# A change to a kernel

A Trainium2 kernel in raw Bass. Each change is traced through the code before it is run; then its result is given, and at the end why.

## The inputs

From the reference program:

~~~python
D_MODEL = 1024
BATCH = 1
SEQ = 256
DEPTH = 4
N_MIXERS = 3
N_A = (DEPTH + 2) // 3
N_B = (DEPTH + 1) // 3
N_C = DEPTH // 3
N_HEADS = 16
HEAD_DIM = D_MODEL // N_HEADS
D_FF = ((8 * D_MODEL // 3 + 127) // 128) * 128
ROPE_THETA = 500000.0
ROT_DIM = HEAD_DIM // 4
Q_BLOCK = 128
EPS = 1e-6
NEG = -1e30
MOBA_BLOCK = 256
MOBA_TOPK = 3
MOBA_Q_CHUNK = 32
MLA_Q_RANK = 384
MLA_KV_RANK = 256
MLA_NOPE = 64
MLA_ROPE = 32
MLA_V = 64
MLA_IN = MLA_Q_RANK + MLA_KV_RANK + MLA_ROPE
DEPTH_2 = 2
HEAD_DIM_2 = 64
DA_HEADS = 4
DA_QK = HEAD_DIM_2
DA_V = 2 * HEAD_DIM_2
DA_WIDTH = DA_HEADS * DA_V
ROT_DIM_2 = HEAD_DIM_2 // 4
SC_WIDTH = 256
SC_GROUPS = 4
CONV_W = 3
GLA_HEADS = 4
GLA_DK = 32
GLA_DV = 64
GLA_KW = GLA_HEADS * GLA_DK
GLA_VW = GLA_HEADS * GLA_DV
GLA_GATE_RANK = 16
GLA_GATE_TEMP = 16.0
GLA_CHUNK = 64
MIX_WIDTH = DA_WIDTH + SC_WIDTH + GLA_VW
IN_WIDTH = 3088
PEER_HEADS = 8
PEER_NKEYS = 128
PEER_EXPERTS = PEER_NKEYS * PEER_NKEYS
PEER_HALF = 128
PEER_TOPK = 16
def setup_inputs(seed=0):
    out = dict(first_inputs(seed))
    for name, value in second_inputs(seed + 1).items():
        if name != "x":
            out[name + "_2"] = value
    return out
def setup_inputs(seed=0):
    import zlib
    import numpy as np
    out = dict(_drawn_inputs(seed))
    spreads = {}
    factors = {'mla_q_norm': 8.0,
     'mla_kv_norm': 5.017,
     'diff_norm_2': 4.348,
     'gla_b_gate_2': 2.971,
     'gla_norm_2': 6.99,
     'norm_ffn_2': 7.541}
    for name, (base, spread) in spreads.items():
        noise = np.random.default_rng([zlib.crc32(name.encode()), seed]).standard_normal(out[name].shape)
        drawn = base * np.exp(spread * noise) if base else spread * noise
        out[name] = __import__('jax').numpy.asarray(drawn.astype(out[name].dtype))
    for name, factor in factors.items():
        out[name] = (out[name] * factor).astype(out[name].dtype)
    return out
~~~

## The kernel

This version passes the check below. Parts that the changes do not touch are left out, as marked.

~~~python
import math
from contextlib import ExitStack
import numpy as np
import concourse.bass as bass
from concourse import mybir
F32 = mybir.dt.float32
U32 = mybir.dt.uint32
I32 = mybir.dt.int32
F32R = mybir.dt.float32r
ALU = mybir.AluOpType
ACT = mybir.ActivationFunctionType
AX = mybir.AxisListType.X
P = 128
D = 1024
TOK = 256
TT = TOK // P
KT = D // P
HEADS = 16
# ... lines 19 to 22 left out
FFN_STEPS = D_FF // FFN_STEP
# ... lines 24 to 36 left out
PK_HEADS, NKEYS, TOPK = 8, 128, 16
EXPERTS = NKEYS * NKEYS
PICKS = PK_HEADS * TOPK
GSLOTS, GCOLS = 4, 512
DSLOTS, DROWS = 2, 256
ROWSLOTS = GSLOTS * KT * GCOLS // D
# ... lines 43 to 48 stand in the diff
class Phase:
    def __init__(self, kind, i=None, j=None, which=None, gain=None, last=None):
        self.kind, self.i, self.j, self.which, self.gain, self.last = kind, i, j, which, gain, last
# ... lines 52 to 66 left out
RAISES = {
# ... lines 68 to 72 left out
    "ffn": dict(wide=2 * FFN_STEPS, wide_read=2 * FFN_STEPS, silu=2 * FFN_STEPS,
                gated=2 * FFN_STEPS, hid_hi=2 * FFN_STEPS, deep=FFN_STEPS, half_deep=1, resid=4, wide_hi=2 * FFN_STEPS,
                wide_lo=2 * FFN_STEPS, deep_hi=FFN_STEPS, deep_lo=FFN_STEPS),
# ... lines 76 to 78 left out
    "moba": dict(wide_hi=12, wide_lo=12, wide=12, wide_read=12, deep=4, half_deep=1, resid=4, rotated=1, turned=8, moved_even=4,
                 moved_odd=4, scores=HEADS, masked=HEADS, row_max=HEADS, exps=HEADS,
                 probs=HEADS, probs_T=HEADS, weights=HEADS, mixed=HEADS, mixed_read=HEADS),
    "mla": dict(wide=18, wide_read=18, deep=4, half_deep=1, resid=4, rotated=3, mean_square=1, rstd=1,
                turned=20, moved_even=10, moved_odd=10,
# ... lines 84 to 94 stand in the diff
    for i in range(DEPTH):
        phases += [Phase("norm_split", gain=("norm_ffn1", i)), Phase("ffn", which=1, i=i),
# ... lines 97 to 105 left out
    for n, ph in enumerate(phases):
        ph.n = n
        ph.at = dict(total)
        for name, count in RAISES[ph.kind].items():
            total[name] = total.get(name, 0) + count
    return phases
def build(nc, A, out, stop=None):
    phases = plan()[:stop]
    ctx = ExitStack()
    with ctx:
        def sb(name, shape, dt=F32):
            return ctx.enter_context(nc.sbuf_tensor(name, shape, dt))
# ... lines 118 to 121 left out
        row_ring = wide_ring[:].rearrange("p a b c -> p (a b c)").rearrange("p (n d) -> p n d", d=D)
        resid = sb("resid", [P, TT, D])
        xn = sb("xn", [P, TT, D])
        xT = sb("xT", [P, KT, TOK])
# ... lines 126 to 135 left out
        def cut(at, *shape):
            n = int(np.prod(shape))
            assert at + n <= 18432, (at, shape)
            v = arena[:, at:at + n]
            names = " ".join("abcd"[:len(shape)])
            if len(shape) == 1:
                return v
            return v.rearrange(f"p ({names}) -> p {names}",
                               **{x: s for x, s in zip("abcd", shape)})
# ... lines 145 to 179 left out
        m2_tmp = cut(14592, 2, 512)
# ... lines 181 to 203 stand in the diff
        mask_T = sb("mask_T", [P, TRI])
# ... lines 205 to 208 left out
        iota16 = sb("iota16", [P, TOPK])
# ... lines 210 to 221 left out
        minus_lam = sb("minus_lam", [P, DEPTH2])
# ... lines 223 to 228 stand in the diff
        S = {name: sem(name) for name in (
# ... lines 230 to 259 left out
            "mixed",
            "mixed_read",
            "rotated",
# ... lines 263 to 274 stand in the diff
            "diag_in", "diag_exp", "diag_ready", "diag_mm",
# ... lines 276 to 284 left out
        wide_in = [sem(f"wide_in{i}") for i in range(GSLOTS)]
        deep_in = [sem(f"deep_in{i}") for i in range(DSLOTS)]
        gain_in = [sem(f"gain_in{i}") for i in range(2)]
        row_in = [sem(f"row_in{i}") for i in range(ROWSLOTS)]
        def seen(count):
            return max(count, 0)
        class Chain:
# ... lines 292 to 297 left out
            def enter(self, r, per):
                self.start, self.per, self.passed = self.n, per, r * per
            def leave(self, passes):
                assert self.n == self.start + self.per
                self.n, self.passed = self.start + passes * self.per, 0
        def half_panel(ph, panel, j):
            if ph.kind == "ffn":
                return panel.rearrange("p k (u j m) -> p k u j m", u=2, j=2)[:, :, :, j]
# ... lines 306 to 311 stand in the diff
            if ph.kind == "sb":
                return of("sb", A["sb_w_qkv"][ph.j], KT, xT)
# ... lines 314 to 337 left out
        pk_groups = [[pk_keys[:, m]] for m in range(2)]
        def turned_to(ph, g):
# ... lines 340 to 348 left out
                return MLA_QK, ml_T[0:MLA_QK, g - 4], 512
# ... lines 350 to 358 stand in the diff
                if n % 2 != (0 if name == "moved_even" else 1):
                    continue
                parts, dst, cols = turned_to(ph, g)
                eng.wait_ge(S["turned"], seen(n + 1))
                src = work[n % 4][0:parts, 0:cols]
                if len(dst.shape) == 3:
                    src = src.rearrange("p (a b) -> p a b", a=dst.shape[1])
                op(dst, src).then_inc(S[name], 1)
        wide_dmas, n = [], [0] * GSLOTS
        for ph in phases:
# ... lines 369 to 380 left out
        def _(sp):
# ... lines 382 to 396 left out
            for ph in phases:
                if ph.kind == "ffn":
# ... lines 399 to 413 left out
                    if head == 3:
                        with sp.Fori(0, 2) as r:
                            for s in range(3, 7):
                                step(r * 4 + s, s)
                    else:
                        for s in range(head, FFN_STEPS):
# ... lines 420 to 426 stand in the diff
                                     w.rearrange("(k p) n -> p k n", p=P)[:, :, c0:c0 + n])]
# ... lines 428 to 431 left out
            last = phases[-1]
            if last.kind == "norm_final":
                sp.wait_ge(S["normed"], last.at["normed"] + 2)
                src = xn
            else:
                sp.wait_ge(S["resid"], last.at.get("resid", 0) + RAISES[last.kind].get("resid", 0))
                src = resid
            sp.dma_start(out[0].rearrange("(t p) d -> p t d", p=P), src[:]).then_inc(S["stored"], 16)
            sp.wait_ge(S["stored"], 16)
        @block.tensor
        def _(pe):
# ... lines 443 to 451 left out
            def split_mm(o, w, x, start, stop):
                mm(o, w[0], x[0], start=start, stop=False, skip_group_check=True)
                mm(o, w[0], x[1], start=False, stop=False, skip_group_check=True)
                return mm(o, w[1], x[0], start=False, stop=stop, skip_group_check=True)
            def split_products(ph):
                for k, (_, _, _, _, _, layout) in enumerate(panels(ph)):
                    for j in range(2):
                        pe.wait_ge(S["wide_lo"], ph.at["wide_lo"] + 2 * k + j + 1)
                        t = ph.at["wide"] + 2 * k + j
                        pe.wait_ge(S["wide_read"], t - 3)
                        for i in range(2):
                            for c in range(KT):
                                if layout == "T":
                                    left = [w[:, j, c, i] for w in (wide_hi, wide_lo)]
                                    right = [x[:, c] for x in (x_hi, x_lo)]
                                else:
                                    left = [x[:, c, i * P:(i + 1) * P] for x in (x_hi, x_lo)]
                                    right = [w[:, j, c].rearrange("p u m -> p (u m)")
                                             for w in (wide_hi, wide_lo)]
                                ins = split_mm(work[t % 4][:, i * TOK:(i + 1) * TOK], left, right,
                                               c == 0, c == KT - 1)
                        ins.then_inc(S["wide"], 1)
# ... lines 474 to 517 left out
            def turn_groups(ph, first, groups):
                for g, tiles in enumerate(groups):
                    n = ph.at["turned"] + first + g
                    pe.wait_ge(S["moved_even" if n % 2 == 0 else "moved_odd"], seen((n - 4) // 2 + 1))
                    for i, src in enumerate(tiles):
                        ins = nc.tensor.transpose(work[n % 4][0:src.shape[1], i * P:(i + 1) * P],
                                                  src, ident[:])
                    ins.then_inc(S["turned"], 1)
# ... lines 526 to 672 left out
            def parallel_mixer(ph):
# ... lines 674 to 724 left out
                for u in range(2 * DA_HEADS + 3):
# ... lines 726 to 730 left out
                    if u >= 3 and u % 2 == 1:
# ... lines 732 to 737 left out
                        mm(o[:, P:256], w[:, P:TOK], v[:, 0], start=True, stop=False,
                           skip_group_check=True)
                        mm(o[:, P:256], w[:, TOK:TRI], v[:, 1], start=False, stop=True,
                           skip_group_check=True).then_inc(S["mixed"], 1)
                pe.wait_ge(S["rotated"], at["rotated"] + 2)
                turn_groups(ph, 4, m2_out_groups)
                pe.wait_ge(S["moved_even"], at["moved_even"] + 4)
                pe.wait_ge(S["moved_odd"], at["moved_odd"] + 4)
# ... lines 746 to 766 stand in the diff
                 "moba": block_attention, "mla": latent_attention, "mix2": parallel_mixer,
                 "peer": product_keys}[ph.kind](ph)
        @block.scalar
        def _(act):
            chain = Chain(act, "act_chain")
            A_ = nc.scalar.activation
            def move(dst, src):
# ... lines 774 to 780 left out
            act.dma_start(resid[:], A["x"][0].rearrange("(t p) d -> p t d", p=P)).then_inc(S["x_in"], 16)
# ... lines 782 to 784 left out
            for i in range(DEPTH2):
# ... lines 786 to 790 left out
                for c in range(2):
                    param(conv_taps[:, i, c], A["conv_w_2"][i].rearrange("j (c p) -> c p j", p=P)[c])
            param(gate_bias[:], A["gla_b_gate_2"].rearrange("l p -> p l"))
# ... lines 794 to 800 stand in the diff
                       accum_out=small[:, t:t + 1]).then_inc(S["square_sum"], 1)
                if ph.kind == "norm":
                    move_turned(act, ph, range(4), move, "moved_even")
                elif ph.kind == "norm_split":
# ... lines 805 to 807 left out
                    for g in range(4):
                        n = ph.at.get("turned", 0) + g
                        act.wait_ge(S["turned"], n + 1)
                        t, half = g // 2, g % 2
                        A_(x_hi[:, 4 * half:4 * half + 4, t * P:(t + 1) * P],
                           work[n % 4][:, :].rearrange("p (a b) -> p a b", a=4),
                           ACT.Copy).then_inc(S["x_hi"], 1)
                    if ph.n + 1 < len(phases):
                        wide_half(phases[ph.n + 1], 0, 1)
            def projections(ph):
                for s in range(1, len(panels(ph))):
                    wide_half(ph, s, 0)
                    wide_half(ph, s, 1)
# ... lines 821 to 826 left out
            def wide_half(ph, s, j, r=None):
                g = ph.at.get("wide", 0) // 2 + s
                need = 16 * wide_dmas[g]
                act.wait_ge(wide_in[g % GSLOTS], need if r is None else r * 32 + need)
                need = ph.at.get("wide", 0) + 2 * (s - 1) + j + 1
                if r is None:
                    act.wait_ge(S["wide"], seen(need))
                else:
                    act.wait_ge(S["wide"], r * 8 + need)
                A_(wide_hi[:, j], half_panel(ph, wide_ring[:, g % GSLOTS], j),
                   ACT.Copy).then_inc(S["wide_hi"], 1)
# ... lines 838 to 922 left out
            def take(ph, turn):
# ... lines 924 to 942 left out
# ... lines 943 to 948 stand in the diff
                l = m2_la[:, 1]
                chain(A_(l, m2_la[:, 0], ACT.Abs))
                chain(A_(l, l, ACT.Exp, scale=-1.0))
                A_(l, l, ACT.Ln, bias=1.0).then_inc(S["decay_l"], 1)
                for t in range(TT):
# ... lines 954 to 956 left out
                    A_(d, d, ACT.Exp).then_inc(S["diag_exp"], 1)
                act.wait_ge(S["qs_in"], i + 1)
                A_(m2_la[:, 2], m2_la[:, 2], ACT.Exp).then_inc(S["qs_exp"], 1)
                take(ph, 6)
                take(ph, 7)
                for n in range(1, 2 * NSUB):
# ... lines 963 to 966 left out
                    A_(k, k, ACT.Exp, scale=-1.0).then_inc(S["ks_exp"], 1)
# ... lines 968 to 972 left out
                act.wait_ge(S["wide_read"], ph.at["wide_read"] + 6)
# ... lines 974 to 976 left out
                for u in range(2 * DA_HEADS + 1):
                    if u < 2 * DA_HEADS:
                        act.wait_ge(S["probs_T"], seen(ph.at.get("probs_T", 0) + u // 2))
# ... lines 980 to 1004 stand in the diff
                 "peer": product_keys}[ph.kind](ph)
        @block.vector
        def _(dve):
            V = nc.vector
            chain = Chain(dve, "dve_chain")
            def move(dst, src):
                return V.tensor_copy(dst, src)
            def wide_half(ph, s, j, r=None):
                need = ph.at.get("wide_hi", 0) + 2 * s + j + 1
                dve.wait_ge(S["wide_hi"], need if r is None else r * 8 + need)
                slot = (ph.at.get("wide", 0) // 2 + s) % GSLOTS
                V.tensor_tensor(wide_lo[:, j], half_panel(ph, wide_ring[:, slot], j),
                                wide_hi[:, j].bitcast(F32), ALU.subtract
                                ).then_inc(S["wide_lo"], 1)
            def split_projections(ph):
                wide_half(ph, 0, 1)
                n_panels = len(panels(ph))
                for k in range(n_panels):
                    for j in range(2):
# ... lines 1024 to 1032 stand in the diff
                            rows, c = ((sb_v, c - 16) if ph.kind == "sb" else
                                       (mo_qk, c) if k < 4 else (mo_v, c - 16))
                            dst, b = rows[:, :, c * P:(c + 2) * P], b.rearrange("p (t n) -> p t n", t=TT)
                        V.tensor_copy(dst, b).then_inc(S["wide_read"], 1)
# ... lines 1037 to 1058 left out
                        V.tensor_copy(dst, b[:, 0:n]).then_inc(S["wide_read"], 1)
# ... lines 1060 to 1314 left out
            def parallel_mixer(ph):
# ... lines 1316 to 1452 left out
                dve.wait_ge(S["mixed"], at.get("mixed", 0) + DA_HEADS)
# ... lines 1454 to 1460 left out
                V.tensor_scalar(small[:, 40:48], small[:, 32:40], 1.0 / DA_V, EPS, ALU.mult,
                                ALU.add).then_inc(S["mean_square"], 1)
# ... lines 1463 to 1467 left out
                V.tensor_tensor(o8, o8, diff_gain[:, i].unsqueeze(1).to_broadcast([P, 8, DA_V]),
# ... lines 1469 to 1583 stand in the diff
                 "peer": product_keys}[ph.kind](ph)
        @block.gpsimd
        def _(pool):
            G = nc.gpsimd
# ... lines 1588 to 1600 left out
            G.affine_select(out=ident[:], in_=ident[:], pattern=[[-1, P]], compare_op=ALU.not_equal,
                            fill=1.0, base=0, channel_multiplier=1).then_inc(S["identity"], 1)
# ... lines 1603 to 1627 left out
            def power(ph, k, dst, src):
# ... lines 1629 to 1667 stand in the diff
                        power(ph, t, small[:, 4 + t:5 + t], small[:, 2 + t:3 + t])
                    k = norms.index(ph)
# ... lines 1670 to 1700 left out
~~~

## The check

Each version is built for the chip and then run in the instruction-level simulator with its race detector on. The run must end, and the outputs must be finite and agree with the reference within bounds. A version can fail by a data race, a semaphore race, a deadlock, NaN or inf, wrong values, a read of memory that it has not written, or a refusal by the build. The simulator fills memory that was never written with NaN and refuses most reads of bytes that still belong to an earlier tile.

## Change 1, to the kernel above

~~~diff
--- before.py
+++ after.py
@@ -43,6 +43,26 @@
 SPLIT = ("ffn", "sb", "moba", "peer")
 NORMS = ("norm", "norm_split", "norm_final")
 BURST = 16
+STEPS = TT * PK_HEADS
+PICK_STAGES = 15
+def on_tensor(step):
+    return range(1, BURST, 2) if step < STEPS - 2 else range(1, BURST, 4)
+GATHERS = [("u", 0)]
+for _step in range(1, STEPS):
+    GATHERS += [("u", _step), ("v", _step - 1)]
+GATHERS += [("v", STEPS - 1)]
+def count_rows():
+    used, mixed, after = 0, 0, {}
+    for table, step in GATHERS:
+        for n in range(BURST):
+            if table == "v" and n in on_tensor(step):
+                mixed += 1
+                after[table, step, n] = ("row_mixed", mixed)
+            else:
+                used += 1
+                after[table, step, n] = ("row_used", used)
+    return used, mixed, after
+ROWS_USED, ROWS_MIXED, ROW_AFTER = count_rows()
 FREQS = [16, ROPE, 16]
 FREQ_AT = [0, 8, 24]
 NFREQ = 32
@@ -84,11 +104,10 @@
                 scores=HEADS, masked=HEADS, row_max=HEADS, exps=HEADS,
                 probs=HEADS, probs_T=HEADS, weights=HEADS, mixed=HEADS, mixed_read=HEADS),
     "mix2": dict(wide=14, wide_read=14, deep=4, half_deep=1, resid=4, rotated=2, mean_square=2, rstd=2,
-                 turned=8, moved_even=4, moved_odd=4,
+                 turned=10, moved_even=5, moved_odd=5,
                  scores=8, masked=8, row_max=8, exps=8, probs=8, probs_T=4, weights=4,
                  mixed=4, mixed_read=4),
-    "peer": dict(wide_hi=8, wide_lo=8, wide=8, wide_read=8, turned=2, moved_even=1, moved_odd=1, key_scores=8,
-                 key_scores_read=8, row_used=4 * PICKS),
+    "peer": dict(wide_hi=8, wide_lo=8, wide=8, wide_read=8, resid=4),
 }
 def plan():
     phases = []
@@ -181,23 +200,11 @@
         m2_mixT = xT
         m2_qsb = xn[:, 0, :].rearrange("p (n h i) -> p n h i", h=GLA_HEADS, i=SUB)
         m2_ks = xn[:, 1, :].rearrange("p (n t) -> p n t", t=TOK)
-        pk_qT = cut(0, 16, TOK)
-        pk_keys, pk_keysT = cut(4096, 2, P), cut(4352, 2, P)
-        pk_v, pk_i = cut(4608, 16, TOPK), cut(4864, 16, TOPK).bitcast(U32)
-        pk_if = cut(5120, 16, TOPK)
-        pk_sc, pk_ci = cut(5376, PK_HEADS, TOPK), cut(5504, PK_HEADS, TOPK).bitcast(U32)
-        pk_den, pk_dots = cut(5632, PK_HEADS), cut(5664, 2, BURST)
-        pk_S = cut(6144, TT, 16, NKEYS)
-        pk_hot = cut(10240, PK_HEADS * TOPK, TOPK)
-        pk_ab, pk_abu = cut(12288, 2, PICKS), cut(12544, 2, PICKS).bitcast(U32)
-        pk_e, pk_gate = cut(12800, 2, PICKS), cut(13056, TT, PICKS)
-        pk_dot, pk_coef = cut(13312, PICKS), cut(13440, PICKS)
-        pk_idx = cut(13568, TT, PICKS).bitcast(U32)
-        pk_burst = cut(13824, 2, BURST).bitcast(U32)
-        head_S, head_v = cut(13856, 2, NKEYS), cut(14112, 2, TOPK)
-        head_i = cut(14144, 2, TOPK).bitcast(U32)
-        head_sc, head_ci = cut(14176, TOPK), cut(14192, TOPK).bitcast(U32)
-        pk_cands = cut(14336, PK_HEADS, TOPK * TOPK)
+        pk_S = cut(0, PK_HEADS, TT, 2, NKEYS)
+        pk_q = cut(4096, 2, 2, TOK)
+        pk_cands = cut(5120, TOPK * TOPK)
+        pk_hot = cut(5376, 2 * TOPK, TOPK)
+        pk_diag = xT[:].rearrange("p c t -> p (c t)").rearrange("p (b n m) -> p b n m", b=2, n=BURST // 2)
         ident = sb("ident", [P, P])
         ones = sb("ones", [P, P])
         later = sb("later", [P, P])
@@ -223,6 +230,24 @@
         conv_taps = sb("conv_taps", [P, DEPTH2, 2, 3])
         gate2 = sb("gate2", [GLA_RANK, DEPTH2, P])
         gate_bias = sb("gate_bias", [P, DEPTH2])
+        pk_keys = sb("pk_keys", [P, 2, P])
+        pk_keysT = sb("pk_keysT", [P, 2, P])
+        pk_v = sb("pk_v", [P, 2, TOPK])
+        pk_i = sb("pk_i", [P, 2, TOPK], U32)
+        pk_if = sb("pk_if", [P, 2, TOPK])
+        pk_sc = sb("pk_sc", [P, 2, TOPK])
+        pk_ci = sb("pk_ci", [P, TOPK], U32)
+        pk_abu = sb("pk_abu", [P, 2, TOPK], U32)
+        pk_ab = sb("pk_ab", [P, 2, TOPK])
+        pk_e = sb("pk_e", [P, 2, TOPK])
+        pk_idx = sb("pk_idx", [P, STEPS, TOPK], U32)
+        pk_neg = sb("pk_neg", [P, 2])
+        pk_gate = sb("pk_gate", [P, 4, TOPK])
+        pk_den = sb("pk_den", [P, 4])
+        pk_rden = sb("pk_rden", [P, 1])
+        pk_dot = sb("pk_dot", [P, 2, BURST])
+        pk_gelu = sb("pk_gelu", [P, 2, BURST])
+        pk_coef = sb("pk_coef", [P, 2, BURST])
         bank = [ctx.enter_context(nc.psum_tensor(f"bank{i}", [P, 512], F32)) for i in range(8)]
         acc = [[bank[0], bank[1]], [bank[2], bank[3]]]
         work = bank[4:8]
@@ -263,12 +288,13 @@
             "key_scores",
             "key_scores_read",
             "row_used",
-            "picked",
-            "dots_moved",
-            "row_asked",
-            "numbers",
+            "row_mixed",
+            "pick_stage",
+            "gate_exp",
             "gelu",
-            "gate_exp_in", "gate_exp",
+            "rden",
+            "coef",
+            "diag_made",
             "decay_x", "decay_l",
             "gate_mm",
             "running",
@@ -306,6 +332,9 @@
             return panel.rearrange("p k (j u m) -> p k j u m", u=2, j=2)[:, :, j]
         def ds(at, n):
             return bass.ds(at, n)
+        def row_at(ph, n):
+            slot = (ph.at["wide"] // 2 + n // 4) % GSLOTS
+            return row_ring[:, 4 * slot + n % 4]
         def panels(ph):
             def of(kind, w, kt, src):
                 return [(w, kt, src, c0, n, lay) for c0, n, lay in panels_of(kind)]
@@ -350,9 +379,11 @@
             if ph.kind == "mix2":
                 if g < 4:
                     return P, m2_qkT[:, 2 * g:2 * g + 2].rearrange("p c t -> p (c t)"), 512
+                if g >= 8:
+                    return P, pk_keysT[:, g - 8], P
                 c, n = ((0, 2), (2, 2), (6, 1), (7, 1))[g - 4]
                 return P, m2_mixT[:, c:c + n].rearrange("p c t -> p (c t)"), n * TOK
-            return P, pk_keysT[:, g], P
+            raise ValueError(ph.kind)
         def move_turned(eng, ph, groups, op, name):
             for g in groups:
                 n = ph.at.get("turned", 0) + g
@@ -420,7 +451,8 @@
                             step(s, s)
                 elif ph.kind in ("sb", "moba", "mla", "mix2", "peer"):
                     if ph.kind == "mix2" and ph.i > 0:
-                        sp.wait_ge(S["row_used"], ph.at["row_used"])
+                        sp.wait_ge(S["row_used"], ROWS_USED * ph.i)
+                        sp.wait_ge(S["row_mixed"], ROWS_MIXED * ph.i)
                     for k, (w, kt, _, c0, n, _) in enumerate(panels(ph)):
                         def cols(slot, w=w, kt=kt, c0=c0, n=n):
                             return [(wide_ring[:, slot, 0:kt, 0:n],
@@ -746,21 +778,46 @@
                 pe.wait_ge(S["conv_done"], i + 1)
                 for k in range(4):
                     out_product(ph, k, m2_mixT)
+                pe.wait_ge(S["keys_in"], 32 * (i + 1))
+                turn_groups(ph, 8, pk_groups)
             def product_keys(ph):
-                split_products(ph)
-                pe.wait_ge(S["keys_in"], 32 * (ph.i + 1))
-                pe.wait_ge(S["wide_read"], ph.at["wide_read"] + 8)
-                turn_groups(ph, 0, pk_groups)
-                pe.wait_ge(S["moved_even"], ph.at["moved_even"] + 1)
-                pe.wait_ge(S["moved_odd"], ph.at["moved_odd"] + 1)
-                for n in range(8):
-                    t, g = n // 4, n % 4
-                    pe.wait_ge(S["key_scores_read"], seen(8 * ph.i + n - 3 if n > 3 else 0))
-                    for i in range(4):
-                        c = 4 * g + i
-                        ins = mm(work[n % 4][:, i * P:(i + 1) * P], pk_qT[:, c, t * P:(t + 1) * P],
-                                 pk_keysT[:, c % 2], start=True, stop=True, skip_group_check=True)
+                at, i = ph.at, ph.i
+                mixer = phases[ph.n - 2].at
+                pe.wait_ge(S["moved_even"], mixer["moved_even"] + 5)
+                pe.wait_ge(S["moved_odd"], mixer["moved_odd"] + 5)
+                for h in range(PK_HEADS):
+                    j = h % 2
+                    pe.wait_ge(S["wide_lo"], at["wide_lo"] + h + 1)
+                    pe.wait_ge(S["wide_read"], at["wide_read"] + max(h - 1, 0))
+                    for m in range(2):
+                        for c in range(KT):
+                            ins = split_mm(work[j][:, m * TOK:(m + 1) * TOK],
+                                           [w[:, j, c, m] for w in (wide_hi, wide_lo)],
+                                           [x[:, c] for x in (x_hi, x_lo)], c == 0, c == KT - 1)
+                    ins.then_inc(S["wide"], 1)
+                    pe.wait_ge(S["wide_read"], at["wide_read"] + h + 1)
+                    pe.wait_ge(S["key_scores_read"], seen(PK_HEADS * i + h - 1 if h > 1 else PK_HEADS * i))
+                    for t in range(TT):
+                        for m in range(2):
+                            o = work[2 + j][:, (2 * t + m) * P:(2 * t + m + 1) * P]
+                            ins = mm(o, pk_q[:, j, m, t * P:(t + 1) * P], pk_keysT[:, m], start=True,
+                                     stop=True, skip_group_check=True)
                     ins.then_inc(S["key_scores"], 1)
+                made = 0
+                for s in range(STEPS):
+                    t = s // PK_HEADS
+                    burst = GATHERS.index(("v", s))
+                    for k, n in enumerate(on_tensor(s)):
+                        made += 1
+                        pe.wait_ge(S["diag_made"], ROWS_MIXED * i + made)
+                        pe.wait_ge(row_in[n], 16 * (len(GATHERS) * i + burst + 1))
+                        first = s % PK_HEADS == 0 and k == 0
+                        last = s % PK_HEADS == PK_HEADS - 1 and k == len(on_tensor(s)) - 1
+                        for h in range(2):
+                            ins = mm(acc[t][h][:, :], pk_diag[:, s % 2, k],
+                                     row_at(ph, n)[:, h * 512:(h + 1) * 512], start=first, stop=last,
+                                     skip_group_check=True)
+                        ins.then_inc(S["row_mixed"], 1)
             pe.wait_ge(S["identity"], 1)
             for ph in phases:
                 {"norm": norm, "norm_split": norm, "norm_final": lambda ph: None, "ffn": ffn, "sb": stick_breaking,
@@ -794,7 +851,6 @@
             def norm(ph):
                 act.wait_ge(S["x_in"], 16)
                 act.wait_ge(S["normed"], ph.at.get("normed", 0))
-                act.wait_ge(S["row_used"], ph.at.get("row_used", 0))
                 for t in range(TT):
                     act.wait_ge(S["resid"], seen(ph.at.get("resid", 0) - 2 * (TT - 1 - t)))
                     A_(xn[:, t], resid[:, t], ACT.Square,
@@ -943,6 +999,8 @@
                 A_(dst, b[:, 0:n], ACT.Copy).then_inc(S["wide_read"], 1)
             def parallel_mixer(ph):
                 i = ph.i
+                act.dma_start(pk_keys[:, 0], A["peer_keys1_2"][i]).then_inc(S["keys_in"], 16)
+                act.dma_start(pk_keys[:, 1], A["peer_keys2_2"][i]).then_inc(S["keys_in"], 16)
                 for turn in range(4):
                     take(ph, turn)
                 act.wait_ge(S["decay_x"], i + 1)
@@ -980,25 +1038,35 @@
                         soft_exp(ph, u)
                     if u >= 2 and u % 2 == 0:
                         move_probs(ph, u // 2 - 1)
-                move_turned(act, ph, range(4, 8), move, "moved_even")
+                move_turned(act, ph, range(4, 10), move, "moved_even")
             def product_keys(ph):
-                act.wait_ge(S["normed"], ph.at["normed"])
-                act.dma_start(pk_keys[:, 0], A["peer_keys1_2"][ph.i]).then_inc(S["keys_in"], 16)
-                act.dma_start(pk_keys[:, 1], A["peer_keys2_2"][ph.i]).then_inc(S["keys_in"], 16)
-                projections(ph)
-                move_turned(act, ph, range(2), move, "moved_even")
-                for n in range(8):
-                    act.wait_ge(S["key_scores"], seen(8 * ph.i + n + 1))
-                    t, g = n // 4, n % 4
-                    A_(pk_S[:, t, 4 * g:4 * g + 4].rearrange("p c n -> p (c n)"), work[n % 4][:, :],
+                i, at = ph.i, ph.at
+                for h in range(PK_HEADS):
+                    if h + 2 < PK_HEADS:
+                        wide_half(ph, (h + 2) // 2, h % 2)
+                    act.wait_ge(S["key_scores"], PK_HEADS * i + h + 1)
+                    A_(pk_S[:, h].rearrange("p t m n -> p (t m n)"), work[2 + h % 2][:, :],
                        ACT.Copy).then_inc(S["key_scores_read"], 1)
-                for t in range(TT):
-                    act.wait_ge(S["gate_exp_in"], seen(2 * ph.i + t + 1))
-                    g = pk_gate[:, t]
-                    A_(g, g, ACT.Exp).then_inc(S["gate_exp"], 1)
-                    act.wait_ge(S["dots_moved"], seen(16 * (2 * ph.i + t) + 8))
-                    act.wait_ge(S["row_used"], ph.at.get("row_used", 0) + 256 * t)
-                    A_(pk_coef, pk_dot, ACT.Gelu).then_inc(S["gelu"], 1)
+                def gates(s):
+                    act.wait_ge(S["pick_stage"], PICK_STAGES * (STEPS * i + s) + 8)
+                    act.wait_ge(S["coef"], STEPS * i + max(s - 3, 0))
+                    A_(pk_gate[:, s % 4], pk_sc[:, s % 2], ACT.Exp, bias=pk_neg[:, s % 2:s % 2 + 1],
+                       accum_out=pk_den[:, s % 4:s % 4 + 1]).then_inc(S["gate_exp"], 1)
+                gates(0)
+                gates(1)
+                made = 0
+                for s in range(STEPS):
+                    if s + 2 < STEPS:
+                        gates(s + 2)
+                    act.wait_ge(S["row_used"], ROWS_USED * i + ROW_AFTER["u", s, BURST - 1][1])
+                    A_(pk_gelu[:, s % 2], pk_dot[:, s % 2], ACT.Gelu).then_inc(S["gelu"], 1)
+                    act.wait_ge(S["coef"], STEPS * i + s + 1)
+                    if s >= 2:
+                        act.wait_ge(S["row_mixed"],
+                                    ROWS_MIXED * i + ROW_AFTER["v", s - 2, on_tensor(s - 2)[-1]][1])
+                    for k, n in enumerate(on_tensor(s)):
+                        A_(pk_diag[:, s % 2, k], ident[:], ACT.Copy,
+                           scale=pk_coef[:, s % 2, n:n + 1]).then_inc(S["diag_made"], 1)
             for ph in phases:
                 {"norm": norm, "norm_split": norm, "norm_final": norm, "ffn": ffn, "sb": stick_breaking,
                  "moba": block_attention, "mla": latent_attention, "mix2": parallel_mixer,
@@ -1024,9 +1092,7 @@
                         t = ph.at["wide"] + 2 * k + j
                         dve.wait_ge(S["wide"], t + 1)
                         b, c = work[t % 4][:, :], 4 * k + 2 * j
-                        if ph.kind == "peer":
-                            dst = pk_qT[:, c:c + 2].rearrange("p c t -> p (c t)")
-                        elif ph.kind == "sb" and k < 4:
+                        if ph.kind == "sb" and k < 4:
                             dst = (sb_qT if k < 2 else sb_kT)[:, c % 8:c % 8 + 2]
                             dst = dst.rearrange("p c t -> p (c t)")
                         else:
@@ -1469,115 +1535,144 @@
                                 ALU.mult).then_inc(S["rotated"], 1)
                 move_turned(dve, ph, range(4, 8), move, "moved_odd")
                 add_deep(ph, 4, 1.0)
-            def top16(lists, carry):
-                def carried():
-                    if carry:
-                        dve.sem_inc(S["carried"])
-                carried()
-                for vals, _, src in lists:
-                    ins = V.max(vals[:, 0:8], src)
-                chain(ins)
-                carried()
-                for vals, idx, src in lists:
-                    V.max_index(idx[:, 0:8], vals[:, 0:8], src)
-                for vals, _, src in lists:
-                    ins = V.match_replace(src, vals[:, 0:8], src, -3e38)
-                chain(ins)
-                carried()
-                for vals, _, src in lists:
-                    ins = V.max(vals[:, 8:16], src)
-                chain(ins)
-                carried()
-                for vals, idx, src in lists:
-                    ins = V.max_index(idx[:, 8:16], vals[:, 8:16], src)
-                chain(ins)
-            def pairs(dst, v1, v2):
-                return V.tensor_tensor(dst.rearrange("p (a b) -> p a b", a=TOPK),
-                                       v1.unsqueeze(2).to_broadcast([P, TOPK, TOPK]),
-                                       v2.unsqueeze(1).to_broadcast([P, TOPK, TOPK]), ALU.add)
-            def pick_heads(t):
-                top16([(pk_v[:, c], pk_i[:, c], pk_S[:, t, c]) for c in range(2 * PK_HEADS)], False)
-                V.tensor_copy(pk_if, pk_i)
-                for h in range(PK_HEADS):
-                    ins = pairs(pk_cands[:, h], pk_v[:, 2 * h], pk_v[:, 2 * h + 1])
-                chain(ins)
-                top16([(pk_sc[:, h], pk_ci[:, h], pk_cands[:, h]) for h in range(PK_HEADS)], False)
-            HEAD_WAITS = 11
-            def pick_head(t, h):
-                chain(V.tensor_copy(head_S, pk_S[:, t, ds(2 * h, 2)]))
-                top16([(head_v[:, m], head_i[:, m], head_S[:, m]) for m in range(2)], True)
-                chain(pairs(pk_cands[:, 0], head_v[:, 0], head_v[:, 1]))
-                top16([(head_sc, head_ci, pk_cands[:, 0])], True)
-                V.tensor_copy(pk_if[:, ds(2 * h, 2)], head_i)
-                V.tensor_copy(pk_ci[:, ds(h, 1)].rearrange("p a b -> p (a b)"), head_ci)
-                chain(V.tensor_copy(pk_sc[:, ds(h, 1)].rearrange("p a b -> p (a b)"), head_sc))
-            def pick(ph, t):
-                g = pk_gate[:, t].rearrange("p (h s) -> p h s", s=TOPK)
-                V.tensor_tensor(g, pk_sc, pk_sc[:, :, 0:1].to_broadcast([P, PK_HEADS, TOPK]),
-                                ALU.subtract).then_inc(S["gate_exp_in"], 1)
-                ci = pk_ci.rearrange("p h s -> p (h s)")
-                V.tensor_scalar(pk_abu[:, 0], ci, 4, None, ALU.logical_shift_right)
-                chain(V.tensor_scalar(pk_abu[:, 1], ci, 15, None, ALU.bitwise_and))
-                chain(V.tensor_copy(pk_ab.rearrange("p a b -> p (a b)"),
-                                    pk_abu.rearrange("p a b -> p (a b)")))
-                shape = [P, PICKS, TOPK]
-                for m in range(2):
-                    chain(V.tensor_tensor(pk_hot, pk_ab[:, m].unsqueeze(2).to_broadcast(shape),
-                                          iota16[:].unsqueeze(1).to_broadcast(shape), ALU.is_equal))
-                    hot = pk_hot.rearrange("p (h s) j -> p h s j", h=PK_HEADS)
-                    which = pk_if.rearrange("p (h m) j -> p h m j", m=2)[:, :, m].unsqueeze(
-                        2).to_broadcast([P, PK_HEADS, TOPK, TOPK])
-                    chain(V.tensor_tensor(hot, hot, which, ALU.mult))
-                    chain(V.tensor_reduce(pk_e[:, m], pk_hot, AX, ALU.add))
-                chain(V.tensor_scalar(pk_e[:, 0], pk_e[:, 0], float(NKEYS), float(ph.i * EXPERTS),
-                                      ALU.mult, ALU.add))
-                V.tensor_tensor(pk_idx[:, t], pk_e[:, 0], pk_e[:, 1], ALU.add).then_inc(S["picked"], 1)
-                dve.wait_ge(S["gate_exp"], seen(2 * ph.i + t + 1))
-                chain(V.tensor_reduce(pk_den, g, AX, ALU.add))
-                chain(V.reciprocal(pk_den, pk_den))
-                chain(V.tensor_tensor(g, g, pk_den.unsqueeze(2).to_broadcast([P, PK_HEADS, TOPK]),
-                                      ALU.mult))
+                move_turned(dve, ph, range(8, 10), move, "moved_odd")
+            def pick_stage(ph, s, n):
+                i, t, h, b = ph.i, s // PK_HEADS, s % PK_HEADS, s % 2
+                S2 = [pk_S[:, h, t, m] for m in range(2)]
+                cands = pk_cands
+                if n == 0:
+                    dve.wait_ge(S["key_scores_read"], PK_HEADS * i + h + 1)
+                else:
+                    dve.wait_ge(S["pick_stage"], PICK_STAGES * (STEPS * i + s) + n)
+                if n == 0:
+                    for m in range(2):
+                        ins = V.max(pk_v[:, m, 0:8], S2[m])
+                elif n == 1:
+                    for m in range(2):
+                        V.max_index(pk_i[:, m, 0:8], pk_v[:, m, 0:8], S2[m])
+                    for m in range(2):
+                        ins = V.match_replace(S2[m], pk_v[:, m, 0:8], S2[m], -3e38)
+                elif n == 2:
+                    for m in range(2):
+                        ins = V.max(pk_v[:, m, 8:16], S2[m])
+                elif n == 3:
+                    for m in range(2):
+                        ins = V.max_index(pk_i[:, m, 8:16], pk_v[:, m, 8:16], S2[m])
+                elif n == 4:
+                    V.tensor_copy(pk_if[:, 0], pk_i[:, 0])
+                    V.tensor_scalar(pk_if[:, 1], pk_i[:, 1], float(i * EXPERTS), None, ALU.add)
+                    ins = V.tensor_tensor(cands.rearrange("p (a b) -> p a b", a=TOPK),
+                                          pk_v[:, 0].unsqueeze(2).to_broadcast([P, TOPK, TOPK]),
+                                          pk_v[:, 1].unsqueeze(1).to_broadcast([P, TOPK, TOPK]), ALU.add)
+                elif n == 5:
+                    dve.wait_ge(S["gate_exp"], STEPS * i + max(s - 1, 0))
+                    ins = V.max(pk_sc[:, b, 0:8], cands)
+                elif n == 6:
+                    V.tensor_scalar(pk_neg[:, b:b + 1], pk_sc[:, b, 0:1], -1.0, None, ALU.mult)
+                    V.max_index(pk_ci[:, 0:8], pk_sc[:, b, 0:8], cands)
+                    ins = V.match_replace(cands, pk_sc[:, b, 0:8], cands, -3e38)
+                elif n == 7:
+                    ins = V.max(pk_sc[:, b, 8:16], cands)
+                elif n == 8:
+                    ins = V.max_index(pk_ci[:, 8:16], pk_sc[:, b, 8:16], cands)
+                elif n == 9:
+                    V.tensor_scalar(pk_abu[:, 0], pk_ci[:], 4, None, ALU.logical_shift_right)
+                    ins = V.tensor_scalar(pk_abu[:, 1], pk_ci[:], 15, None, ALU.bitwise_and)
+                elif n == 10:
+                    ins = V.tensor_copy(pk_ab[:], pk_abu[:])
+                elif n == 11:
+                    shape = [P, 2 * TOPK, TOPK]
+                    ins = V.tensor_tensor(pk_hot, pk_ab[:].rearrange("p m s -> p (m s)").unsqueeze(
+                        2).to_broadcast(shape), iota16[:].unsqueeze(1).to_broadcast(shape), ALU.is_equal)
+                elif n == 12:
+                    hot = pk_hot.rearrange("p (m s) j -> p m s j", m=2)
+                    ins = V.tensor_tensor(hot, hot, pk_if[:].unsqueeze(2).to_broadcast(
+                        [P, 2, TOPK, TOPK]), ALU.mult)
+                elif n == 13:
+                    ins = V.tensor_reduce(pk_e[:].rearrange("p m s -> p (m s)"), pk_hot, AX, ALU.add)
+                else:
+                    ins = V.scalar_tensor_tensor(out=pk_idx[:, s], in0=pk_e[:, 0], scalar=float(NKEYS),
+                                                 in1=pk_e[:, 1], op0=ALU.mult, op1=ALU.add)
+                ins.then_inc(S["pick_stage"], 1)
             def product_keys(ph):
-                split_projections(ph)
-                move_turned(dve, ph, range(2), move, "moved_odd")
-                dve.wait_ge(S["key_scores_read"], 8 * ph.i + 4)
-                pick_heads(0)
-                pick(ph, 0)
-                dve.wait_ge(S["key_scores_read"], 8 * ph.i + 8)
-                used = ph.at.get("row_used", 0)
-                for t in range(TT):
-                    with dve.Fori(0, PICKS // BURST) as r:
-                        if t == 0:
-                            chain.enter(r, HEAD_WAITS)
-                            pick_head(1, r)
-                            chain.leave(PK_HEADS)
-                        for n in range(BURST):
-                            base = used + 256 * t
-                            dve.wait_ge(row_in[n], r * 16 + (16 * (base // BURST) + 16))
-                            V.tensor_tensor_reduce(out=row_ring[:, n], in0=row_ring[:, n],
-                                                   in1=xn[:, t], scale=1.0, scalar=0.0, op0=ALU.mult,
-                                                   op1=ALU.add, accum_out=pk_dots[:, 0, n:n + 1]
-                                                   ).then_inc(S["row_used"], 1)
-                        dve.wait_ge(S["row_used"], r * BURST + (used + 256 * t + BURST))
-                        V.tensor_copy(pk_dot[:, ds(r * BURST, BURST)], pk_dots[:, 0]
-                                      ).then_inc(S["dots_moved"], 1)
-                        dve.wait_ge(S["dots_moved"], r + (16 * (2 * ph.i + t) + 1))
-                    if t == 0:
-                        pick(ph, 1)
-                    dve.wait_ge(S["gelu"], seen(2 * ph.i + t + 1))
-                    chain(V.tensor_tensor(pk_coef, pk_coef, pk_gate[:, t], ALU.mult))
-                    with dve.Fori(0, PICKS // BURST) as r:
-                        V.tensor_copy(pk_dots[:, 1], pk_coef[:, ds(r * BURST, BURST)]
-                                      ).then_inc(S["dots_moved"], 1)
-                        dve.wait_ge(S["dots_moved"], r + (16 * (2 * ph.i + t) + 9))
-                        for n in range(BURST):
-                            base = used + 256 * t + PICKS
-                            dve.wait_ge(row_in[n], r * 16 + (16 * (base // BURST) + 16))
-                            V.scalar_tensor_tensor(out=resid[:, t], in0=row_ring[:, n],
-                                                   scalar=pk_dots[:, 1, n:n + 1], in1=resid[:, t],
-                                                   op0=ALU.mult, op1=ALU.add
-                                                   ).then_inc(S["row_used"], 1)
-                            dve.wait_ge(S["row_used"], r * BURST + (base + n + 1))
+                i, at = ph.i, ph.at
+                def copy_q(h):
+                    dve.wait_ge(S["wide"], at["wide"] + h + 1)
+                    dve.wait_ge(S["key_scores"], PK_HEADS * i + max(h - 1, 0))
+                    V.tensor_copy(pk_q[:, h % 2].rearrange("p m t -> p (m t)"), work[h % 2][:, :]
+                                  ).then_inc(S["wide_read"], 1)
+                def split_head(h):
+                    wide_half(ph, h // 2, h % 2)
+                def pick(s):
+                    for n in range(PICK_STAGES):
+                        pick_stage(ph, s, n)
+                def dot(s, n):
+                    burst = GATHERS.index(("u", s))
+                    dve.wait_ge(row_in[n], 16 * (len(GATHERS) * i + burst + 1))
+                    V.tensor_tensor_reduce(out=row_at(ph, n), in0=row_at(ph, n), in1=xn[:, s // PK_HEADS],
+                                           scale=1.0, scalar=0.0, op0=ALU.mult, op1=ALU.add,
+                                           accum_out=pk_dot[:, s % 2, n:n + 1]).then_inc(S["row_used"], 1)
+                def reciprocal(s):
+                    dve.wait_ge(S["gate_exp"], STEPS * i + s + 1)
+                    V.reciprocal(pk_rden[:], pk_den[:, s % 4:s % 4 + 1]).then_inc(S["rden"], 1)
+                def coefficients(s):
+                    dve.wait_ge(S["rden"], STEPS * i + s + 1)
+                    dve.wait_ge(S["gelu"], STEPS * i + s + 1)
+                    if s >= 2:
+                        dve.wait_ge(S["diag_made"],
+                                    ROWS_MIXED * i + ROW_AFTER["v", s - 2, on_tensor(s - 2)[-1]][1])
+                    V.scalar_tensor_tensor(out=pk_coef[:, s % 2], in0=pk_gelu[:, s % 2], scalar=pk_rden[:, 0:1],
+                                           in1=pk_gate[:, s % 4], op0=ALU.mult, op1=ALU.mult
+                                           ).then_inc(S["coef"], 1)
+                def accumulate(s):
+                    t, burst = s // PK_HEADS, GATHERS.index(("v", s))
+                    dve.wait_ge(S["coef"], STEPS * i + s + 1)
+                    for n in range(BURST):
+                        if n in on_tensor(s):
+                            continue
+                        dve.wait_ge(row_in[n], 16 * (len(GATHERS) * i + burst + 1))
+                        dve.wait_ge(S["row_used"], ROWS_USED * i + ROW_AFTER["v", s, n][1] - 1)
+                        V.scalar_tensor_tensor(out=resid[:, t], in0=row_at(ph, n),
+                                               scalar=pk_coef[:, s % 2, n:n + 1], in1=resid[:, t],
+                                               op0=ALU.mult, op1=ALU.add).then_inc(S["row_used"], 1)
+                def add_mixed(t):
+                    s = PK_HEADS * t + PK_HEADS - 1
+                    dve.wait_ge(S["row_used"], ROWS_USED * i + ROW_AFTER["v", s, BURST - 1 - (BURST - 1 in on_tensor(s))][1])
+                    dve.wait_ge(S["row_mixed"], ROWS_MIXED * i + ROW_AFTER["v", s, on_tensor(s)[-1]][1])
+                    for h in range(2):
+                        r = resid[:, t, h * 512:(h + 1) * 512]
+                        V.tensor_tensor(r, acc[t][h][:, :], r, ALU.add).then_inc(S["resid"], 1)
+                split_head(1)
+                copy_q(0)
+                split_head(2)
+                pick(0)
+                copy_q(1)
+                split_head(3)
+                pick(1)
+                copy_q(2)
+                split_head(4)
+                for s in range(STEPS):
+                    for n in range(BURST):
+                        if s == 0 and n in (2, 4, 6):
+                            copy_q(n // 2 + 2)
+                            split_head(n // 2 + 4)
+                        if s == 0 and n in (8, 10):
+                            copy_q(n // 2 + 2)
+                        dot(s, n)
+                        if s + 2 < STEPS and n < PICK_STAGES:
+                            pick_stage(ph, s + 2, n)
+                        if s > 0 and n == 3:
+                            reciprocal(s - 1)
+                        if s > 0 and n == 5:
+                            coefficients(s - 1)
+                    if s > 0:
+                        accumulate(s - 1)
+                    if s == PK_HEADS:
+                        add_mixed(0)
+                reciprocal(STEPS - 1)
+                coefficients(STEPS - 1)
+                accumulate(STEPS - 1)
+                add_mixed(1)
             for ph in phases:
                 {"norm": norm, "norm_split": norm, "norm_final": norm, "ffn": ffn, "sb": stick_breaking,
                  "moba": block_attention, "mla": latent_attention, "mix2": parallel_mixer,
@@ -1629,39 +1724,23 @@
                 pool.wait_ge(S["mean_square"], ph.at.get("mean_square", 0) + k + 1)
                 G.tensor_tensor(dst, src, minus_half[:, 0:src.shape[1]], ALU.pow).then_inc(S["rstd"], 1)
             def gather(ph):
-                used = ph.at.get("row_used", 0)
-                tables = [A["peer_u_2"].rearrange("l e d -> (l e) d"),
-                          A["peer_v_2"].rearrange("l e d -> (l e) d")]
-                pool.wait_ge(S["wide"], ph.at["wide"] + 8)
-                for t in range(TT):
-                    pool.wait_ge(S["picked"], seen(2 * ph.i + t + 1))
-                    for m in range(2):
-                        base = used + 256 * t + PICKS * m
-                        def burst(r, parity, first):
-                            c = r * (2 * BURST) + parity * BURST
-                            G.tensor_copy(pk_burst[:, parity], pk_idx[:, t, ds(c, BURST)]
-                                          ).then_inc(S["numbers"], 1)
-                            k = (base // BURST) + parity + 1
-                            pool.wait_ge(S["numbers"], r * 2 + k)
-                            for n in range(BURST):
-                                if not first:
-                                    pool.wait_ge(S["row_used"],
-                                                 r * 2 * BURST + (base + parity * BURST + n - BURST + 1))
-                                    pool.sem_inc(S["row_asked"])
-                                G.indirect_dma_start(
-                                    row_ring[:, n], None, tables[m],
-                                    bass.IndirectOffsetOnAxis(ap=pk_burst[:, parity, n:n + 1], axis=0)
-                                ).then_inc(row_in[n], 16)
-                        if base == 0:
-                            burst(0, 0, True)
-                            burst(0, 1, False)
-                            with pool.Fori(1, PICKS // BURST // 2) as r:
-                                for parity in range(2):
-                                    burst(r, parity, False)
+                i = ph.i
+                tables = {"u": A["peer_u_2"].rearrange("l e d -> (l e) d"),
+                          "v": A["peer_v_2"].rearrange("l e d -> (l e) d")}
+                for b, (table, s) in enumerate(GATHERS):
+                    if table == "u":
+                        pool.wait_ge(S["pick_stage"], PICK_STAGES * (STEPS * i + s + 1))
+                    for n in range(BURST):
+                        if b == 0:
+                            pool.wait_ge(S["wide_lo"], ph.at["wide_lo"] + 2 * (n // 4 + 1))
                         else:
-                            with pool.Fori(0, PICKS // BURST // 2) as r:
-                                for parity in range(2):
-                                    burst(r, parity, False)
+                            name, count = ROW_AFTER[(*GATHERS[b - 1], n)]
+                            per = ROWS_USED if name == "row_used" else ROWS_MIXED
+                            pool.wait_ge(S[name], per * i + count)
+                        G.indirect_dma_start(
+                            row_at(ph, n), None, tables[table],
+                            bass.IndirectOffsetOnAxis(ap=pk_idx[:, s, n:n + 1], axis=0)
+                        ).then_inc(row_in[n], 16)
             for ph in phases:
                 if ph.kind in NORMS:
                     for t in range(TT):
~~~

### Trace

1. The diff, hunk by hunk.
- Constants: STEPS = 16, PICK_STAGES = 15, `on_tensor`, GATHERS (32 bursts), ROW_AFTER.
- RAISES: mix2 turned 8 to 10, moved 4 to 5 each; peer loses turned, moved, key_scores and row_used, and gains resid=4.
- Arena: peer views shrink to pk_S, pk_q, pk_cands, pk_hot; pk_diag lies on xT; the other pk_ names become own SBUF tensors.
- Semaphores: picked, dots_moved, row_asked, numbers and gate_exp_in go; row_mixed, pick_stage, rden, coef and diag_made come.
- `row_at` maps row n to wide_ring slots; `turned_to` gains g >= 8.
- SP: mix2 with i > 0 waits on row_used and row_mixed.
- PE: key transposes move to mix2; per-head projections use work[0..1], key scores work[2..3], row mixing acc.
- ACT: norm loses its row_used wait; key loads move to mix2; per-head copies, gates, gelu and diagonals.
- DVE: staged picks, dots, coefficients, accumulate, add_mixed.
- Pool: 32 unrolled bursts of 16 gathers.

2. Constants. on_tensor gives 8 rows for steps 0..13 and 4 for 14 and 15, so ROWS_MIXED = 14*8 + 2*4 = 120 and ROWS_USED = 512 - 120 = 392. GATHERS runs u0, u1, v0, u2, v1, ..., u15, v14, v15. DVE runs dot(0), dot(1), accumulate(0), dot(2), accumulate(1): the same order, so the row_used numbering matches.

3. Turn counts. mix2 plus peer was 8+2 turned and 5+5 moved; it is now 10 and 5+5 in mix2 alone. ACT's `range(4, 10)` and DVE's `range(8, 10)` move groups 8 and 9, and PE waits `mixer["moved_even"] + 5` and `mixer["moved_odd"] + 5` before reading pk_keysT. phases[ph.n - 2] is mix2 if one norm_split stands between; that line of the plan is left out. The offset stays even, so parity holds.

4. Space. The new tensors add about 4.6 KiB per partition (keys 1 KiB, keysT 1 KiB, idx 1 KiB, the rest small). The limit cannot be compared, since other allocations are left out. pk_diag is 2*8*128 = 2048 elements, exactly xT's 8*256.

5. The removed norm wait on row_used. Does the next Square overwrite xn while dots still read it? Norm for t=0 waits for resid at the total less 2, met by add_mixed(0), which DVE issues after dot(8) and which waits for accumulate(7)'s count; dots of t=0 came before that. For t=1 add_mixed(1) closes it. add_mixed raises resid 2+2 = 4, as RAISES states.

6. PSUM banks in the head loop. PE for head h writes work[h%2] after `at["wide_read"] + max(h - 1, 0)`, so head h-2 has been copied. The score bank work[2+j] waits key_scores_read 8i+h-1, so head h-2 has been read. pk_q's reuse waits key_scores max(h-1, 0) in copy_q. These close.

7. First-burst slots. Pool waits `2 * (n // 4 + 1)` wide_lo counts, that is, panel n//4 fully split; rows 4*slot..4*slot+3 lie in exactly that slot (4096 elements, four rows). No overwrite of unread weights.

8. Now the cross-engine order at the start of peer, i = 0, counts relative to the phase. DVE issues: split_head(1), copy_q(0), split_head(2), pick(0), copy_q(1), split_head(3), pick(1), copy_q(2), split_head(4), then loop s=0. Splits 0..4 and copies 0..2 are therefore available before the loop. Head h's scores need wide_read h+1, that is copy_q(h).
- pick(0), pick(1): stage 5 waits gate_exp >= max(s-1,0) = 0 in both cases; passes.
- pick(1) stage 0 needs key_scores_read 2, which follows copy_q(1); passes.

9. Loop s=0. At n=0, dot(0,0) needs the first gather, for which Pool needs pick_stage 15 and wide_lo 2: met. pick_stage(2,0) needs key_scores_read 3, after copy_q(2): met. At n=2, copy_q(3) and split_head(5). At n=4, copy_q(4) and split_head(6); wide_hi 7 comes from ACT's h=4 trip, which needs key_scores 4 (copy_q(3)) from trip 3: met. Rows 4..7 need wide_lo 4: met, so dot(0,5) runs.

10. At n=5 comes pick_stage(ph, 2, 5): `dve.wait_ge(S["gate_exp"], STEPS * i + max(s - 1, 0))` with s = 2 asks for gate_exp >= 1. Who raises it? Only the `gates` activation on ACT, `.then_inc(S["gate_exp"], 1)`. Can gates(0) have run by then? ACT issues `gates(0)` after `for h in range(PK_HEADS)`, and each trip of that loop waits `key_scores >= PK_HEADS * i + h + 1`, up to 8.

11. ACT by hand: trip h=4 waits key_scores 5, met through copy_q(4). Trip h=5 issues wide_half for head 7 (wide 6 is met, since split_head(5) has run) and then waits key_scores 6. PE raises the sixth after `pe.wait_ge(S["wide_read"], at["wide_read"] + h + 1)` with h=5, that is wide_read +6. The sixth wide_read is copy_q(5), which DVE issues at s=0, n=6. DVE stands at n=5.

12. The cycle is: DVE at gate_exp 1 <- ACT gates(0) <- ACT key_scores 6 <- PE wide_read 6 <- DVE copy_q(5), one trip later in the same program. Could a leftover count release it? In layer 0 nothing has raised gate_exp: in the printed lines only peer uses it. Layer 1 would ask 17 while layer 0 leaves 16. Could the engine step over the wait? The Trainium skill describes each engine's instruction stream with its own sequencer, and VectorE's queue as strict FIFO; copy_q(5) stands behind the wait. No closing line exists.

13. Remaining places. pk_dot's reuse: coefficients(s) waits gelu s+1 before dot(s+2). pk_coef waits diag_made of s-2, pk_diag waits row_mixed of s-2. The gathers reuse row n after ROW_AFTER of the previous burst. acc[t][h] are four separate banks, each starting once. add_mixed(0)'s last DVE row is 14 (15 is on the tensor engine), add_mixed(1)'s is 15. These hold in steady state. The later gate_exp waits (s+1 at loop s, met by ACT's trip s-2) would close too; only the start-up overlap with the head loop does not.

14. Weighing: the stop in steps 10 to 12 occurs on every schedule and in the first peer phase. The unseen space total is the only thing that could come earlier. Forecast: the version hangs, with DVE waiting on gate_exp, ACT on key_scores and PE on wide_read.

Verdict before the run: it deadlocks (chance of passing: 3 in 100).

### Result

The version deadlocked.

~~~text
DeadlockException: Deadlock detected!
simulate(): machine quiescent with 9 timeline(s) still parked — deadlock:
  Core 0: PE waits for ACT, ACT waits for PE.
  The program has branches, so an instruction said to be still to come may never run.
  Core 0: PE is stuck at I-12818 (EventSemaphore, just before kernel.py:803): wide_read (Sem115) is 249 and must be >= 250. ACT I-17381 (Activation, kernel.py:999) would add 1, but comes 219 instructions after I-17133, where ACT is stuck; 24 more instructions would add to it.
  Core 0: ACT is stuck at I-17133 (Activation, kernel.py:1048): key_scores (Sem134) is 5 and must be >= 6. PE I-12822 (Matmult, kernel.py:803) would add 1, but comes 4 instructions after I-12818, where PE is stuck; 10 more instructions would add to it.
  Core 0: DVE is stuck at I-21276 (Max, kernel.py:1569): gate_exp (Sem139) is 0 and must be >= 1. ACT I-17140 (Activation, kernel.py:1053) would add 1, but comes 4 instructions after I-17133, where ACT is stuck; 31 more instructions would add to it.
  Core 0: PL is stuck at I-25168 (RegisterMove, just before kernel.py:1740): wide_lo (Sem109) is 219 and must be >= 220. DVE I-21281 (TensorTensor, kernel.py:1084) would add 1, but comes 3 instructions after I-21276, where DVE is stuck; 8 more instructions would add to it.
  Core 0: SP is stuck at I-1217 (Eve
~~~

## Trying a fix

Steps 10 to 12 found this fault. DVE's stop at `gate_exp` 0 of 1 is step 10, ACT's at `key_scores` 5 of 6 is step 11, and PE's at `wide_read` 249 of 250 is the missing sixth copy. Pool's `wide_lo` 219 of 220 follows from DVE; the SP line is cut.

~~~diff
--- before.py
+++ after.py
@@ -1042,4 +1042,9 @@
             def product_keys(ph):
                 i, at = ph.i, ph.at
+                def gates(s):
+                    act.wait_ge(S["pick_stage"], PICK_STAGES * (STEPS * i + s) + 8)
+                    act.wait_ge(S["coef"], STEPS * i + max(s - 3, 0))
+                    A_(pk_gate[:, s % 4], pk_sc[:, s % 2], ACT.Exp, bias=pk_neg[:, s % 2:s % 2 + 1],
+                       accum_out=pk_den[:, s % 4:s % 4 + 1]).then_inc(S["gate_exp"], 1)
                 for h in range(PK_HEADS):
                     if h + 2 < PK_HEADS:
@@ -1048,11 +1053,6 @@
                     A_(pk_S[:, h].rearrange("p t m n -> p (t m n)"), work[2 + h % 2][:, :],
                        ACT.Copy).then_inc(S["key_scores_read"], 1)
-                def gates(s):
-                    act.wait_ge(S["pick_stage"], PICK_STAGES * (STEPS * i + s) + 8)
-                    act.wait_ge(S["coef"], STEPS * i + max(s - 3, 0))
-                    A_(pk_gate[:, s % 4], pk_sc[:, s % 2], ACT.Exp, bias=pk_neg[:, s % 2:s % 2 + 1],
-                       accum_out=pk_den[:, s % 4:s % 4 + 1]).then_inc(S["gate_exp"], 1)
-                gates(0)
-                gates(1)
+                    if h in (1, 2):
+                        gates(h - 1)
                 made = 0
                 for s in range(STEPS):
~~~

`gates(0)` now follows trip 1 and `gates(1)` trip 2. Their `pick_stage` counts 8 and 23 come from `pick(0)` and `pick(1)`, which DVE issues before `copy_q(1)` and `copy_q(2)`, so neither closes a new cycle. `gate_exp` 1 then needs nothing from the sixth head, and `copy_q(5)` is reached. Counts and space are unchanged. The main risk is a race or wrong values in the row phase, which the stop hid, or in left-out lines. Chance of passing: 80 in 100.

The patched version passed the check.

The pass confirms that moving `gates` into trips 1 and 2 cures the cycle, and that no race or wrong value was hidden behind it in this check; the patched version was not run on a chip. No order beyond need is added: `key_scores` 2 and 3 already stand behind `pick(0)` and `pick(1)` on DVE. No part of the change is given up.

## Why change 1 failed

An engine does not pass a wait at the head of its stream, so an increment that needs work behind that wait never comes. This rests on the code's program order and on the Trainium skill's page on PSUM, which calls the ScalarE and VectorE queues strict FIFO.

The opening line of the message names only PE and ACT, and for `wide_read` it names ACT's activation at kernel.py:999, which belongs to `take` in a later mixer phase. The increment due next is DVE's `copy_q(5)`, and it stands behind DVE's wait on `gate_exp`; the cycle therefore runs through all three engines.

Before the change, DVE issued all of `split_projections(ph)` before `pick(ph, 0)` waited on gate_exp, so ACT's eight key-score trips needed no copy behind that wait. A chip would hang likewise (not run).

The trace in hindsight. Steps 10 to 12 decided the case and hold. The message also settles the space doubt of step 4, since the build finished and the simulator ran, and the leftover-count question of step 12, since gate_exp reads 0. The pass of the patched version bears out step 13: once the start-up cycle is gone, the row phase runs through both layers. Step 3 rested on the left-out phase order, and step 8 on split 0 being done in left-out lines.

To carry over. When a serial head loop is interleaved with later work on several engines, take each new wait in the start-up trips and check that neither its producer, nor anything ahead of the producer in that engine's stream, needs work queued behind the wait, directly or through other engines.
